# A change to a kernel

A Trainium2 kernel in raw Bass. Each change is traced through the code before it is run; then its result is given, and at the end why.

## The inputs

From the reference program:

~~~python
D_MODEL = 1024
BATCH = 1
SEQ = 256
DEPTH = 2
N_MIXERS = 4
N_HEADS = 8
HEAD_DIM = D_MODEL // N_HEADS
ROPE_THETA = 10000.0
Q_BLOCK = 128
HG_CHUNK = 64
DA_HALF = HEAD_DIM // 2
NSA_GROUPS = 2
NSA_HPG = N_HEADS // NSA_GROUPS
CMP_BLOCK = 32
CMP_STRIDE = 16
SLC_BLOCK = 64
SLC_TOPK = 16
WINDOW = 512
NSA_Q_BLOCK = 64
D_FF = 2816
N_EXPERTS = 8
TOP_K = 2
D_FF_EXPERT = 3584
MOE_BLOCK = 128
LN_EPS = 1e-5
NEG = -1e30
FORCE = 1e9
DEEPNORM_ALPHA = (2 * DEPTH) ** 0.25
DEEPNORM_BETA = (8 * DEPTH) ** -0.25
N_A_LAYERS = DEPTH // 2
N_B_LAYERS = DEPTH - N_A_LAYERS
CONV_WIDTH = 31
N_HEADS_2 = 16
HEAD_DIM_2 = D_MODEL // N_HEADS_2
D_FF_2 = 4 * D_MODEL
D_PLE = 256
EPS = 1e-6
NEG_BIG = -1e30
_drawn_inputs = setup_inputs
def setup_inputs(seed=0):
    out = dict(first_inputs(seed))
    for name, value in second_inputs(seed + 1).items():
        if name != "x":
            out[name + "_2"] = value
    return out
def setup_inputs(seed=0):
    import zlib
    import numpy as np
    out = dict(_drawn_inputs(seed))
    spreads = {}
    factors = {'hg_lb': 8.0,
     'hg_norm_g': 8.0,
     'da_norm_g': 8.0,
     'mix_norm_2': 3.388,
     'conv_b_pw1_2': 8.0,
     'conv_b_dw_2': 4.07,
     'conv_ln_g_2': 3.149,
     'conv_ln_b_2': 8.0,
     'conv_b_pw2_2': 2.697,
     'kv_norm_2': 6.17,
     'ple_norm_2': 8.0}
    for name, (base, spread) in spreads.items():
        noise = np.random.default_rng([zlib.crc32(name.encode()), seed]).standard_normal(out[name].shape)
        drawn = base * np.exp(spread * noise) if base else spread * noise
        out[name] = __import__('jax').numpy.asarray(drawn.astype(out[name].dtype))
    for name, factor in factors.items():
        out[name] = (out[name] * factor).astype(out[name].dtype)
    return out
~~~

## The kernel

This version passes the check below. Parts that the changes do not touch are left out, as marked.

~~~python
import math
from contextlib import ExitStack
import numpy as np
import concourse.bass as bass
from concourse import mybir
P = 128
D = 1024
SEQ = 256
NB = SEQ // P
KT = D // P
NH = 8
DEPTH = 2
W = 512
HALF = W // 2
D_FF, D_FFE = 2816, 3584
NE = 8
# ... lines 17 to 23 left out
RING = 3
RAW = 7
SPLITS = 3
CH = KT * W
MAX_EXTRA = SEQ * 2 // (P + 1)
F32 = mybir.dt.float32
F32R = mybir.dt.float32r
I32 = mybir.dt.int32
# ... lines 32 to 38 left out
C_KEY = C_IOTA + P
C_EVAL = C_KEY + NE
C_ONES = C_EVAL + NE
C_END = C_ONES + P
# ... lines 43 to 92 left out
        self.used = self.sums = 0
# ... lines 94 to 142 left out
def _program(nc, t, ctx):
    def sb(name, shape, dt=F32):
        return ctx.enter_context(nc.sbuf_tensor(name, shape, dt))
    def sem(name):
        return ctx.enter_context(nc.semaphore(name))
    acc = ctx.enter_context(nc.psum_tensor("acc", [P, 4, W], F32))
# ... lines 149 to 152 left out
    cst = sb("cst", [P, C_END])
# ... lines 154 to 161 left out
    wh = sb("wh", [P, SPLITS, CH // 2], F32R)
# ... lines 163 to 165 left out
    arena = sb("arena", [P, 5, 2 * D])
# ... lines 167 to 180 left out
    lam = sb("lam", [P, 4 * 64 + 8])
# ... lines 182 to 185 left out
    rt = few_rows[:, :].rearrange("p (i b n) -> p i b n", i=16, b=NB)
    ex = lam[:, 0:8 * NE].rearrange("p (i n) -> p i n", i=8)
    slot = sb("slot", [P, NB, NE + MAX_EXTRA])
    gate = sb("gate", [P, NB, NE + MAX_EXTRA])
# ... lines 190 to 209 left out
    flat = lambda a: a.rearrange("p a b -> p (a b)")
# ... lines 211 to 218 left out
    hgS = [a.rearrange("p (s n) -> p s n", s=8)[:, 0:NS] for a in (flat(half[:, :, :]), lf[:, 0, :])]
# ... lines 220 to 223 left out
    at_s = arena[:, 0, 0:D].rearrange("p (i c n) -> p i c n", i=2, c=2)
    at_p = arena[:, 0, D:2 * D].rearrange("p (i c n) -> p i c n", i=2, c=2)
    HALF_ROWS = [slice(0, 64), slice(64, P)]
    qz = [as_cm(a) for a in (qT_, spare)]
    kz = [kT, as_cm(rows)]
    BIAS_ROWS = [slice(64, 65), slice(0, 1)]
    ident_r, mask_r = (pe_parts[:, 1, i * P:(i + 1) * P] for i in range(2))
    xgh, xgl = xTh[:, :, 0:P], xTl[:, :, 0:P]
    y = as_tm(arena[:, 0, :])
    give_banks = [acc[:, 2, :], acc[:, 3, :], up[:, 0, :], up[:, 1, :]]
# ... lines 234 to 239 stand in the diff
    give = arena[:, 2, 2 * P:4 * P].rearrange("p (b n) -> p b n", b=NB)
    pickT = hTl[:, 1, 0:2 * P]
    PADC = CONV - 1
    uT = flat(arena[:, 0:2, :])[:, 0:KT * (SEQ + PADC)].rearrange("p (k n) -> p k n", k=KT)
    cT = as_cm(arena[:, 2, :])
    ctm = as_tm(arena[:, 3, :])
# ... lines 246 to 248 left out
    diag = arena[:, 3, :].rearrange("p (i n) -> p i n", i=DIAGS)
    EARLY = 6
    squares = arena[:, 3, D:2 * D]
    vec_rows = arena[0:10 * KT, 2, D:D + P]
    wdw_rows = arena[0:CONV, 0, D:2 * D]
    p_tm = [arena[:, 0, i * W:(i + 1) * W].rearrange("p (b n) -> p b n", b=NB) for i in range(DEPTH)]
    p_T = [half[:, i, :].rearrange("p (k n) -> p k n", k=2) for i in range(DEPTH)]
    p_w = [arena[:, i, :].rearrange("p (k n) -> p k n", k=2) for i in (1, 3)]
    p_out = arena[:, 4, :]
    p_kept = nc.dram_tensor("ple_rows", (DEPTH, P, 2 * D), F32, kind="Internal").ap()
# ... lines 259 to 298 left out
    EU = D_FFE // W
    before_moe = len(pl.halves)
    assert before_moe % SPLITS == 0
    c_after = pl.chunk
    FIRST, PASS = 4, 6 * EU
    LAST = NE - 1
    assert PASS % RAW == 0 and PASS % SPLITS == 0
    def counter(reg, first):
        def at(per, plus):
# ... lines 308 to 313 stand in the diff
            eng.wait_ge(s, n)
    T_cv = pl.take_turns(4)
# ... lines 316 to 322 left out
    after = []
# ... lines 324 to 374 left out
        sem(n) for n in ("ple_in", "ple_weights", "ple_turned", "ple_copied", "ple_product", "ple_out", "ple_kept", "ple_rows"))
# ... lines 376 to 390 left out
        sem(n) for n in ("hg_decay", "hg_exp", "hg_scaled", "hg_scores", "hg_masked", "hg_out", "hg_square", "hg_gated"))
    at_S, at_sm, at_e, at_w, at_T, at_Te, at_O, at_sq, at_og = (
        sem(n) for n in ("at_scores", "at_masked", "at_exp", "at_weights", "at_turned", "at_copied", "at_out",
                         "at_square", "at_kept"))
    s_hn = sem("s_hn")
    s_hid_hi, s_hid = sem("hidden_high"), sem("hidden_low")
    s_last = sem("last_squares")
# ... lines 398 to 404 stand in the diff
    f_L, f_T, f_A, f_D, f_C, f_CT, f_ct = (
        sem(n) for n in ("f_logits", "f_turned", "f_act", "f_vec", "f_sum", "f_sumT", "f_sumT_sb"))
# ... lines 407 to 422 left out
    told_by = {"used": s_used, "up": s_up, "acc": s_acc}
# ... lines 424 to 426 left out
        at = tile % 2 * SEQ
# ... lines 428 to 446 left out
    def _(sp):
        ld = lambda out, in_, s: sp.dma_start(out, in_).then_inc(s, 16)
        kp = lambda w: w.rearrange("(k p) n -> p k n", p=P)
        def wait_part(c, part):
            if RING <= c < c_after or c >= c_after + RING:
                before = (c - RING, part)
                sp.wait_ge(s_lo, (pl.halves.index(before) if before in pl.halves else pl.last_half[c - RING]) + 1)
# ... lines 454 to 503 left out
        def load_half(at, t_, p, w, k, cols_, n, waits=True):
            x = half_no(t_, p)
            if waits:
                sp.wait_ge(moe["lo"], at(PASS, x + 1))
# ... lines 508 to 512 left out
        def load_down(at, t_, p, w, u):
            for part in (1, 0) if u == 0 else (0, 1):
                load_half(at, t_, p + part, w, u * W + part * HALF, slice(0, D), 2, waits=u > 0 or part == 1)
        def expert(at, e, following):
            gate_w, up_w, down_w = (weight(n, e) for n in ("moe_w_gate", "moe_w_up", "moe_w_down"))
            if following is not None:
                following = [weight(n, following) for n in ("moe_w_gate", "moe_w_up")]
            for t_ in range(1, EU + 1):
                if t_ < EU:
                    load_gate_up(at, t_, (gate_w, up_w), t_)
                elif following is not None:
                    load_gate_up(at, t_, following, 0)
                load_down(at, t_, 4 if t_ < EU or following is not None else 0, down_w, t_ - 1)
        sp.wait_ge(s_lo, before_moe)
        load_gate_up(counter(0, 0), 0, [weight(n, 0) for n in ("moe_w_gate", "moe_w_up")], 0)
# ... lines 528 to 531 left out
        with sp.If(n_extra > 0):
            with sp.Fori(0, n_extra) as j:
                e, following = (sp.value_load(extra_i[0:1, bass.ds(j + x, 1)], min_val=0, max_val=NE - 1) for x in range(2))
# ... lines 535 to 537 left out
        for i in range(4):
            if i < RING:
                sp.wait_ge(moe["lo"], counter(n_extra, NE)(PASS, RAW - 5 + 2 * i))
# ... lines 541 to 571 left out
    def _(pool):
# ... lines 573 to 583 left out
        with nc.allow_non_contiguous_dma(reason="small parameters"):
# ... lines 585 to 590 left out
            def clear_halves(before):
                for c in range(2):
                    nc.gpsimd.memset(qz[c][HALF_ROWS[1 - c], :, :], 0.0).then_inc(s_qz, 1)
                    pool.wait_ge(s_qz, before + c + 1)
# ... lines 595 to 614 left out
            def link(ins):
                nonlocal chain
                chain += 1
                ins.then_inc(p_ch, 1)
                pool.wait_ge(p_ch, chain)
            def total(out, a):
                for n in (4, 2):
                    link(nc.gpsimd.tensor_tensor(a[..., 0:n], a[..., 0:n], a[..., n:2 * n], ALU.add))
                link(nc.gpsimd.tensor_tensor(out, a[..., 0:1], a[..., 1:2], ALU.add))
# ... lines 624 to 629 left out
            w2 = slot[:, :, 0:NE]
# ... lines 631 to 636 left out
            link(nc.gpsimd.tensor_copy(extra[:, 0:1], cst[:, C_EVAL + LAST:C_EVAL + NE]))
            for j in range(MAX_EXTRA):
                oh, wk = ex[:, 2, :], rt[:, 12]
                ohw = oh.unsqueeze(1).broadcast_to([P, NB, NE])
                link(nc.gpsimd.tensor_scalar(oh, rank, float(j + 1), None, ALU.is_equal))
                link(nc.gpsimd.tensor_tensor(oh, oh, over, ALU.mult))
                link(nc.gpsimd.tensor_tensor(ex[:, 3, :], oh, cst[:, C_EVAL:C_EVAL + NE], ALU.mult))
                total(extra[:, 1 + j:2 + j], ex[:, 3, :])
                link(nc.gpsimd.tensor_tensor(wk, w2, ohw, ALU.mult))
                total(slot[:, :, NE + j:NE + j + 1], wk)
                link(nc.gpsimd.tensor_scalar(slot[:, :, NE + j], slot[:, :, NE + j], -1.0 * P, None, ALU.add))
                link(nc.gpsimd.tensor_tensor(wk, gate[:, :, 0:NE], ohw, ALU.mult))
# ... lines 649 to 654 stand in the diff
                pool.wait_ge(moe["row_no"], at(1, 0))
                nc.gpsimd.indirect_dma_start(fetched, None, kept[:, :], bass.IndirectOffsetOnAxis(row_no[:, 0:1], 0)).then_inc(moe["fetched"], 16)
# ... lines 657 to 663 stand in the diff
            load_rows(t["conv_b_pw2_2"][0])
            pool.wait_ge(s_ppe, 8)
            pool.dma_start(p_kept[1], p_out).then_inc(s_pk, 16)
# ... lines 667 to 673 left out
    def _(act):
        f = nc.scalar.activation
        chain = 0
        def link(ins):
            nonlocal chain
            chain += 1
            ins.then_inc(a_ch, 1)
            act.wait_ge(a_ch, chain)
        def copy_turn(t_, out, in_):
            act.wait_ge(s_T, t_ + 1)
            f(out, in_, ACT.Copy).then_inc(s_Te, 1)
# ... lines 685 to 690 left out
        def split(n=1):
            nonlocal nsplit
            for _ in range(n):
# ... lines 694 to 697 left out
                if q == 0:
                    act.wait_ge(s_first, 16)
                    f(wh[:, 0, 0:D], raw_half(0)[:, 0:D], ACT.Copy).then_inc(s_qh, 1)
                    act.wait_ge(s_second, 16)
                    f(wh[:, 0, D:2 * D], raw_half(0)[:, D:2 * D], ACT.Copy).then_inc(s_hi, 1)
# ... lines 703 to 709 left out
                f(wh[:, q % SPLITS, :], raw_half(q), ACT.Copy).then_inc(s_hi, 1)
                nsplit += 1
        def turn_hi(tt, out, in_, **kw):
            act.wait_ge(s_T, tt + 1)
            f(out, in_, ACT.Copy, **kw).then_inc(s_Th, 1)
# ... lines 715 to 746 left out
        def layer_norms(turned=None, between=None, gain=None, bias=LN_BIAS):
# ... lines 748 to 762 left out
        def ple_out(n):
            act.wait_ge(s_pp, n + 1)
            f(p_out[:, n % 4 * W:(n % 4 + 1) * W], (acc[:, 0, :], acc[:, 1, :], up[:, 1, :], acc[:, 0, :])[n] if n < 4 else acc[:, n - 4, :],
              ACT.Copy).then_inc(s_ppe, 1)
# ... lines 767 to 784 left out
        for i, c in enumerate(HG_CHUNKS):
# ... lines 786 to 803 left out
            if i == 6:
                act.wait_ge(s_lbA, 1 + NB)
                f(lf_first[0], lf[:, :, 0:HALF], ACT.Copy).then_inc(hg_fh, 1)
# ... lines 807 to 816 left out
            if i == 3:
                act.wait_ge(s_big, 16)
                for b in range(NB):
                    f(lev[b][:, :, :], big[:, H_LEV + (1 - b) * P:H_LEV + (1 - b) * P + 2 * W].rearrange("p (a n) -> p a n", a=2),
                      ACT.Copy).then_inc(hg_lev, 1)
        act.wait_ge(s_lbA, 1 + 2 * NB)
        act.wait_ge(s_up, g_hg + 8 * NB)
        for n in range(NH * NB + 3):
            if n == 1:
                f(lfh[:, :, HALF:W], lf[:, :, HALF:W], ACT.Copy).then_inc(hg_fh, 1)
            elif 2 <= n < 2 + NB:
                f(lfh[:, n - 2, W:D], lf[:, n - 2, W:D], ACT.Copy).then_inc(hg_fh, 1)
# ... lines 829 to 832 left out
            if 3 <= n < NH * NB + 3:
# ... lines 834 to 836 left out
                if b == 0:
                    f(hgX, hg_cross, ACT.Copy).then_inc(hg_x, 1)
# ... lines 839 to 845 left out
        def mlp(g0, ts, gate, width, down_halves, scale=None, after_turns=None, by_block=False):
# ... lines 847 to 867 left out
        for w, w_hi in ((wr, wrh), (wf, wfh)):
            f(w_hi[:, :, :], w[:, :, :], ACT.Copy).then_inc(s_wh, 1)
# ... lines 870 to 872 left out
        f(lam[:, 256:258], lam[:, 256:258], ACT.Exp).then_inc(s_lbA, 1)
        split(1)
        for c in range(6):
# ... lines 876 to 882 left out
            if c == 1:
                act.wait_ge(s_cst, 16)
                for part, src in ((ident_r, ident), (mask_r, causal[:, P:2 * P])):
                    f(part, src, ACT.Copy).then_inc(at_mask, 1)
# ... lines 887 to 896 left out
        for n in range(NA + 3):
            if n < NA:
                exps(n, n % NB, 0, pair_bank(n), 4)
            if 1 <= n <= NA:
# ... lines 901 to 903 left out
                f(half[:, m % 2, 0:w], tp[:, m % 2, 0:w], ACT.Copy).then_inc(at_Te, 1)
# ... lines 905 to 913 left out
        for i in range(DEPTH):
            f(half[:, i, :], up[:, i, :], ACT.Copy).then_inc(s_pTe, 1)
# ... lines 916 to 926 left out
        def split_half(at, t_, p):
            x = half_no(t_, p)
            act.wait_ge(m_ready[x % RAW], at(PASS // RAW * 16, 16 * (x // RAW + 1)))
            if x >= SPLITS:
                freed_by, n = (("up", t_), ("used", 3 * t_ - 1), ("down", t_ - 1), ("used", 3 * t_), ("gate", t_ + 1),
                               ("used", 3 * t_ + 1))[p]
                if x < 2 * SPLITS + 1 and isinstance(at(1, 0), int):
                    freed_by, n = {3: ("used", 1), 4: ("gate", 1), 5: ("used", 2), 6: ("up", 1)}[x]
                act.wait_ge(moe[freed_by], at({"used": 3 * EU}.get(freed_by, EU), n) if x >= FIRST else n)
            f(wh[:, x % SPLITS, :], raw[:, x % RAW, :], ACT.Copy).then_inc(moe["hi"], 1)
        def gathered(at, q):
            act.wait_ge(moe["gath"], at(2, q + 1))
            f(xgh[:, 4 * q:4 * q + 4, :], acc[:, 2 + q, :].rearrange("p (k n) -> p k n", k=4), ACT.Copy).then_inc(moe["xgh"], 1)
        def turned_hidden(at, t_):
            act.wait_ge(moe["T"], at(EU, t_))
            f(hTh[:, 0, :], tp[:, 0, :], ACT.Copy).then_inc(moe["Th"], 1)
        def gate_act(at, t_):
# ... lines 944 to 958 stand in the diff
                    split_half(at, t_, 0)
                    split_half(at, t_, 1)
                turned_hidden(at, t_)
                if down:
                    split_half(at, t_, 4)
# ... lines 964 to 971 stand in the diff
                    split_half(at, t_, 5)
                for q in range(2):
                    if t_ == EU - 1 and following is not None:
                        if q == 0:
                            act.wait_ge(moe["up"], at(EU, EU))
                        gathered(following, q)
                    if t_ < EU - 1 or following is not None:
                        split_half(at, t_ + 1, q)
        start = counter(0, 0)
        split_half(start, 0, 0)
        act.wait_ge(s_turned_in, 1)
        f(vecs[:, :, :], tp[:, 0, 0:10 * KT].rearrange("p (a k) -> p a k", k=KT), ACT.Copy).then_inc(s_vecs, 1)
        f(wdw[:, :, :], tp[:, 1, 0:KT * CONV].rearrange("p (k j) -> p k j", j=CONV), ACT.Copy).then_inc(s_vecs, 1)
        act.wait_ge(s_gap, 1)
        f(rt[:, 7, :, 0:1], rt[:, 7, :, 0:1], ACT.Sigmoid).then_inc(s_rp, 1)
# ... lines 987 to 991 left out
        split_half(start, 0, 2)
        split_half(start, 0, 3)
# ... lines 994 to 1002 stand in the diff
            with act.Fori(0, n_extra) as j:
                expert(counter(j, LAST), counter(j, LAST - 1), counter(j, NE))
        expert(counter(n_extra, LAST), counter(n_extra, LAST - 1), None)
        last_split = len(pl.halves)
        final = counter(n_extra, LAST)
        warm_up(ACT.Sqrt)
        act.wait_ge(moe["down"], final(EU, EU - 1))
        split(1)
        act.wait_ge(moe["used"], final(3 * EU, 3 * EU))
        split(1)
        expert_out(final)
# ... lines 1014 to 1028 left out
        def diagonals(xs):
            for x in xs:
# ... lines 1031 to 1034 left out
                f(diag[:, x % DIAGS, :], ident, ACT.Copy, scale=wdw[:, CV_PE[x // CONV], x % CONV:x % CONV + 1]).then_inc(cv_diag, 1)
# ... lines 1036 to 1058 left out
        for x, (b, q) in enumerate(COLUMNS):
# ... lines 1060 to 1068 left out
                f(xTh[:, 4 * q:4 * q + 4, b * P:(b + 1) * P], stage[:, tt % 2, :].rearrange("p (k n) -> p k n", k=4),
                  ACT.Copy).then_inc(s_Th, 1)
        split(2)
        for i, d in enumerate(after):
            if i == 1:
# ... lines 1074 to 1077 left out
                for c in range(4):
                    split()
                    if c == 1:
                        act.wait_ge(s_ncz, 1)
                        act.wait_ge(f_L, 1)
                        f(few[0:NH2, :], acc[0:NH2, 3, 0:SEQ], ACT.Copy).then_inc(s_few, 1)
# ... lines 1084 to 1101 left out
                f(ncT[0:NH2, :], acc[0:NH2, 1, 0:SEQ], ACT.Copy, scale=-1.0).then_inc(f_ct, 1)
# ... lines 1103 to 1116 left out
                for n in range(NA + 2):
                    if n < NA:
                        exps(n, n % NB, NA, at_s[:, n % 2], 2)
                    if 1 <= n <= NA:
# ... lines 1121 to 1123 left out
                        f(half[:, m % 2, 0:w], tp[:, m % 2, 0:w], ACT.Copy).then_inc(at_Te, 1)
# ... lines 1125 to 1138 left out
            def squared(u, x):
# ... lines 1140 to 1143 left out
                f(hidden_pair(u, x)[0], stage[:, x, :], ACT.Copy).then_inc(s_hid_hi, 1)
# ... lines 1145 to 1206 left out
        for b in range(NB):
            act.wait_ge(s_r, NB * H_FIN + b + 1)
            f(o[:, b, 0:W], o[:, b, 0:W], ACT.Copy, scale=row_scale[b]).then_inc(s_finA, 1)
    @block.vector
    def _(dve):
        V = nc.vector
        chain = 0
        def link(ins):
            nonlocal chain
            chain += 1
            ins.then_inc(d_ch, 1)
            dve.wait_ge(d_ch, chain)
# ... lines 1219 to 1307 left out
        turned = 0
        def wait_turn():
            nonlocal turned
            turned += 1
            dve.wait_ge(s_Th, turned)
        def turn_lo(out, hi, in_):
            wait_turn()
            V.tensor_tensor(out, in_, hi.bitcast(F32), ALU.subtract).then_inc(s_Te, 1)
        def to_channels(t0, gain=None, src=None, order=BLOCKS, places=range(2 * NB), parts=(xTh, xTl)):
            for i in places:
# ... lines 1318 to 1320 left out
                hi, lo = (x[:, at[0], at[1]] for x in parts)
# ... lines 1322 to 1330 left out
        dve.sem_inc(moe["lo"], RAW)
        dve.sem_inc(moe["added"], 4)
# ... lines 1333 to 1355 left out
        for i, c in enumerate(HG_CHUNKS):
            if i < 7:
                split()
            for b in range(NB):
# ... lines 1360 to 1379 left out
                else:
                    V.tensor_tensor(o[:, b, (c - 6) * W:(c - 5) * W].rearrange("p (j n) -> p j n", n=P),
                                    hf.rearrange("p (j n) -> p j n", n=P),
                                    gn[:, :].unsqueeze(1).broadcast_to([P, 4, P]), ALU.mult).then_inc(s_st, 1)
                last_turn[g % 2] = t_hg[s] if t_hg[s] is not None else last_turn[g % 2]
            e3 = lb_cols
            if i == 2:
# ... lines 1387 to 1391 left out
                V.tensor_tensor(lb_diag, ident.unsqueeze(1).broadcast_to([P, KT, P]),
                                e3[:, 3, :].unsqueeze(2).broadcast_to([P, KT, P]), ALU.mult).then_inc(lb_D, 1)
            if i < 7:
                split()
            if i == 0:
# ... lines 1397 to 1401 left out
                V.tensor_tensor(e3[:, 0:3, :], e3[:, 0:3, :], e3[:, 3:4, :].broadcast_to([P, 3, KT]), ALU.subtract).then_inc(s_lbD, 1)
# ... lines 1403 to 1435 left out
        def head_norms(k):
            dve.wait_ge(s_hn, k + 1)
            link(V.reciprocal(rs[:, :, :], rs[:, :, :]))
            for b in range(NB):
                ob = o[:, b, :].rearrange("p (j n) -> p j n", n=P)
                V.tensor_tensor(ob, ob, rs[:, b, :].unsqueeze(2).broadcast_to([P, NH, P]), ALU.mult).then_inc(s_norm, 1)
# ... lines 1442 to 1445 left out
        layer_norm(accb, A_HG, turned=T_ff, between=split)
# ... lines 1447 to 1488 left out
        layer_norm(accb, A_FF, turned=T_da)
# ... lines 1490 to 1570 left out
        layer_norm(accb, A_DA, turned=T_moe)
        dve.wait_ge(s_rl, 2)
        L, one1, one2, w1, w2, tot, G = (rt[:, i] for i in range(7))
# ... lines 1574 to 1595 left out
        link(V.tensor_tensor(gate[:, :, 0:NE], G, w1, ALU.add))
        dve.wait_ge(s_rl, 3)
        link(V.tensor_tensor(slot[:, :, 0:NE], tot, up[:, 1, 0:NB * NE].rearrange("p (b n) -> p b n", b=NB), ALU.mult))
        def split_half(at, t_, p):
            x = half_no(t_, p)
            dve.wait_ge(moe["hi"], at(PASS, x + 1))
            V.tensor_tensor(wl[:, x % SPLITS, :], raw[:, x % RAW, :], wh[:, x % SPLITS, :].bitcast(F32),
                            ALU.subtract).then_inc(moe["lo"], 1)
        def choose(column):
# ... lines 1605 to 1610 stand in the diff
        def gathered(at, q):
            dve.wait_ge(moe["xgh"], at(2, q + 1))
            V.tensor_tensor(xgl[:, 4 * q:4 * q + 4, :], acc[:, 2 + q, :].rearrange("p (k n) -> p k n", k=4),
                            xgh[:, 4 * q:4 * q + 4, :].bitcast(F32), ALU.subtract).then_inc(moe["xg"], 1)
        def turned_hidden(at, t_):
            dve.wait_ge(moe["Th"], at(EU, t_))
            V.tensor_tensor(hTl[:, 0, :], tp[:, 0, :], hTh[:, 0, :].bitcast(F32), ALU.subtract).then_inc(moe["Te"], 1)
        def gate_times_up(at, t_):
            dve.wait_ge(moe["act"], at(EU, t_ + 1))
# ... lines 1620 to 1647 stand in the diff
                turned_hidden(at, t_)
                if down:
                    split_half(at, t_, 4)
                split_half(at, t_, down + 1)
                if t_ == 5 and by_dma:
                    dve.wait_ge(moe["row"], following(1, 0))
                    V.tensor_copy(row_f[:, :], acc[:, 2, 0:1]).then_inc(moe["row_f"], 1)
                if t_ == EU - 1 and following is not None:
                    for q in range(2):
                        gathered(following, q)
                        split_half(at, t_ + 1, q)
                    gate_times_up(at, t_)
                elif t_ < EU or following is not None:
                    gate_times_up(at, t_)
                    if t_ < EU - 1 or following is not None:
                        for q in range(2):
                            split_half(at, t_ + 1, q)
        start = counter(0, 0)
        choose(slice(0, 1))
        split_half(start, 0, 0)
        dve.wait_ge(s_rl, 4)
        link(V.tensor_scalar(ex[:, 0, :], tp[:, 1, 0:NE], float(P), None, ALU.is_gt))
        dve.sem_inc(s_over, 1)
        for q in range(2):
            gathered(start, q)
        for p in range(1, 4):
            split_half(start, 0, p)
# ... lines 1675 to 1684 stand in the diff
            with dve.Fori(0, n_extra) as j:
                expert(counter(j, LAST), counter(j, LAST - 1), counter(j, NE), bass.ds(j + NE, 1))
        final = counter(n_extra, LAST)
        expert(final, counter(n_extra, LAST - 1), None, None)
# ... lines 1689 to 1702 stand in the diff
            for k in tiles:
                src = uT[:, k, j:j + SEQ]
                if j == 0:
# ... lines 1706 to 1767 left out
        for i, d in enumerate(after):
            if i == 1:
# ... lines 1770 to 1819 left out
                for n in range(NA + 3):
# ... lines 1821 to 1837 left out
                    if 3 <= n:
# ... lines 1839 to 1844 left out
                        V.tensor_tensor(o[:, b, j * P:(j + 1) * P].rearrange("p (c n) -> p c n", c=2),
                                        acc[:, m % 2, 0:P].rearrange("p (c n) -> p c n", c=2),
                                        a.unsqueeze(2).broadcast_to([P, 2, HD2]), ALU.mult).then_inc(at_og, 1)
# ... lines 1848 to 1869 left out
            def low(u, x):
                hi, lo = hidden_pair(u, x)
                dve.wait_ge(s_st, d["g_ff"] + NB * u + x + 1)
                dve.wait_ge(s_hid_hi, hidden_no(i, u, x))
                V.tensor_tensor(lo, stage[:, x, :], hi.bitcast(F32), ALU.subtract).then_inc(s_hid, 1)
# ... lines 1875 to 1960 left out
    def _(pe):
# ... lines 1962 to 2003 left out
        def half_products(out, b, w, part, start=True, second=None, first_block=None, before_low=None):
            hi, lo = (a[:, :, b * P:(b + 1) * P] for a in (xTh, xTl)) if b > 0 or first_block is None else first_block
# ... lines 2006 to 2123 left out
        def mlp(g0, ts, t0, tiles, down_halves, enter=None, order=BLOCKS, before_last=None, inside_last=None):
            units = len(ts) // NB
            def down(u, b, q, w, x, ready, inside=None):
# ... lines 2127 to 2344 left out
        def gather(at):
            pe.wait_ge(moe["picked"], at(1, 1))
            for q in range(2):
# ... lines 2348 to 2351 left out
                ins.then_inc(moe["gath"], 1)
        def number_rows(at):
# ... lines 2354 to 2356 left out
            ins.then_inc(moe["row"], 1)
        def turn_fetched(at):
            pe.wait_ge(moe["fetched"], at(16, 0))
            pe.wait_ge(moe["row_f"], at(1, 0))
            for q in range(2):
                for k in range(4):
                    ins = nc.tensor.transpose(acc[:, 2 + q, k * P:(k + 1) * P], fetched[:, (4 * q + k) * P:(4 * q + k + 1) * P], ident)
                ins.then_inc(moe["gath"], 1)
        def high_ready(at, t_, p, n):
            x = half_no(t_, p)
            pe.wait_ge(moe["hi"], at(PASS, x + 1))
            return [w[:, x % SPLITS, :].rearrange("p (k n) -> p k n", k=n) for w in (wh, wl)]
        def low_ready(at, t_, p):
            pe.wait_ge(moe["lo"], at(PASS, RAW + half_no(t_, p) + 1))
        def gate_up(at, t_, i, part, experts=None):
# ... lines 2372 to 2384 left out
        def gate_products(at, t_, experts=None):
            wait_count(pe, moe["act"], at(EU, t_))
            for part in range(2):
                gate_up(at, t_, 0, part, experts).then_inc(moe["gate" if part else "used"], 1)
        def up_products(at, t_):
            for part in range(2):
                gate_up(at, t_, 1, part).then_inc(moe["up" if part else "used"], 1)
        def turn_hidden(at, t_):
            pe.wait_ge(moe["st"], at(EU, t_))
            wait_count(pe, moe["Te"], at(EU, t_ - 1))
# ... lines 2395 to 2404 stand in the diff
                          for k in range(2) for n in range(2)]
                for k, n, t_k, c_ in places:
                    mm(acc[:, n, :], hTh[:, 0, t_k], w_hi[:, k, c_], start=t_ == 1 and part == 0 and k == 0, stop=False)
                if part == 0:
                    pe.wait_ge(moe["Te"], at(EU, t_))
                for k, n, t_k, c_ in places:
                    mm(acc[:, n, :], hTl[:, 0, t_k], w_hi[:, k, c_], start=False, stop=False)
                low_ready(at, t_, p + part)
                for k, n, t_k, c_ in places:
# ... lines 2414 to 2431 stand in the diff
                turn_hidden(at, t_)
# ... lines 2433 to 2460 stand in the diff
            with pe.Fori(0, n_extra) as j:
# ... lines 2462 to 2470 stand in the diff
            return lambda x: pe.wait_ge(s_h, 2 * NB * stage + x + 1)
        def turn_ready(t0, stage, places, order=BLOCKS):
# ... lines 2473 to 2475 left out
        def enter_cv(b, part):
            if part == 0:
# ... lines 2478 to 2488 stand in the diff
                    keep_busy(acc[:, 3, :], 5)
        def taps(i):
# ... lines 2491 to 2519 left out
        for i, d in enumerate(after):
# ... lines 2521 to 2609 left out
            def down(u, b, q, w, x, inside=None):
# ... lines 2611 to 2658 left out
USED = ["x", "hg_w_in", "hg_lb", "hg_norm_g", "hg_w_out", "da_w_in", "da_lam", "da_norm_g", "da_w_out",
# ... lines 2660 to 2664 left out
def declare(nc, inputs):
    arrays, t = {}, {}
    consts, hg_tables = constant_table()
    given = {n: inputs[n] for n in USED} | {"consts": consts, "hg_tables": hg_tables, "headrow": head_rows()}
# ... lines 2669 to 2681 left out
~~~

## The check

Each version is built for the chip and then run in the instruction-level simulator with its race detector on. The run must end, and the outputs must be finite and agree with the reference within bounds. A version can fail by a data race, a semaphore race, a deadlock, NaN or inf, wrong values, a read of memory that it has not written, or a refusal by the build. The simulator fills memory that was never written with NaN and refuses most reads of bytes that still belong to an earlier tile.

## Change 1, to the kernel above

~~~diff
--- before.py
+++ after.py
@@ -234,6 +234,15 @@
     kept = nc.dram_tensor("kept_rows", (SEQ, D), F32, kind="Internal").ap()
     row_f, row_no = lam[:, 261:262], extra_i[:, 2 + MAX_EXTRA:3 + MAX_EXTRA]
     fetched = arena[:, 4, 0:D]
+    STORED = NE - 2
+    expert_rows = nc.dram_tensor("expert_rows", (STORED * P, D), F32, kind="Internal").ap()
+    back = [arena[:, 4, b * D:(b + 1) * D] for b in range(NB)]
+    out_rows = arena[:, 2, D:2 * D]
+    back_no = lam[:, 160:160 + 2 * NB].bitcast(I32)
+    back_f, back_w = (lam[:, 64 + i * 2 * NB:64 + (i + 1) * 2 * NB].rearrange("p (c b) -> p c b", c=2) for i in range(2))
+    in_block, place, chosen, wk_back = (lam[:, 80 + i * NB * NE:80 + (i + 1) * NB * NE].rearrange("p (b n) -> p b n", b=NB)
+                                        for i in range(4))
+    stored_e, first_row = (lam[:, 144 + i * NE:144 + (i + 1) * NE] for i in range(2))
     token_no = lam[:, 262:262 + NB]
     yeh, yel = xTh[:, :, P:2 * P], xTl[:, :, P:2 * P]
     pick = arena[:, 2, 0:2 * P].rearrange("p (b n) -> p b n", b=NB)
@@ -308,6 +317,8 @@
             n = first * per + plus
             return n if isinstance(reg, int) else reg * per + n
         return at
+    def late(at):
+        return lambda per, plus: at(per, plus - STORED * per)
     half_no = lambda t, p: FIRST + 6 * (t - 1) + p if t else p
     def wait_count(eng, s, n):
         if not isinstance(n, int) or n > 0:
@@ -398,7 +409,9 @@
     s_h, s_sq, s_ms, s_rt, s_r = (sem(n) for n in ("rows_ready", "squared", "mean_square", "root", "row_scale"))
     s_rl, s_rp, s_ra, s_rd = sem("router_logits"), sem("router_places"), sem("router_act"), sem("router_done")
     moe = {n: sem(f"moe_{n}") for n in ("picked", "given", "gath", "xgh", "xg", "turned", "pickT", "gate", "up", "act", "st", "T", "Th", "Te",
-                                      "hi", "lo", "used", "down", "yeh", "yel", "give", "added", "row", "row_f", "row_no", "fetched")}
+                                      "hi", "lo", "used", "down", "yeh", "yel", "give", "added", "row", "row_f", "row_no", "fetched",
+                                      "out", "stored", "folded")}
+    s_back = [sem(f"rows_back{b}") for b in range(NB)]
     m_ready = [sem(f"moe_ready{r}") for r in range(RAW)]
     cv_dw, cv_n = sem("conv_done"), sem("conv_normed")
     cv_diag, cv_tap, cv_sum = sem("conv_diagonals"), sem("conv_taps"), sem("conv_sums")
@@ -649,6 +662,21 @@
                 total(gate[:, :, NE + j:NE + j + 1], wk)
             link(nc.gpsimd.tensor_copy(extra_i[:, 0:2 + MAX_EXTRA], extra[:, :]))
             pool.sem_inc(s_rd, 1)
+            each = lambda a: a.unsqueeze(1).broadcast_to([P, NB, NE])
+            evals = cst[:, C_EVAL:C_EVAL + NE]
+            link(nc.gpsimd.tensor_scalar(in_block, w2, P + 0.5, None, ALU.is_lt))
+            link(nc.gpsimd.tensor_scalar(stored_e, evals, STORED - 0.5, None, ALU.is_lt))
+            link(nc.gpsimd.tensor_tensor(in_block, in_block, each(stored_e), ALU.mult))
+            link(nc.gpsimd.tensor_scalar(first_row, evals, float(P), None, ALU.mult))
+            link(nc.gpsimd.tensor_tensor(place, w2, each(first_row), ALU.add))
+            for c in range(2):
+                link(nc.gpsimd.tensor_tensor(chosen, in_block, rt[:, 1 + c], ALU.mult))
+                link(nc.gpsimd.tensor_tensor(wk_back, chosen, place, ALU.mult))
+                total(back_f[:, c, :].unsqueeze(2), wk_back)
+                link(nc.gpsimd.tensor_tensor(wk_back, chosen, gate[:, :, 0:NE], ALU.mult))
+                total(back_w[:, c, :].unsqueeze(2), wk_back)
+            link(nc.gpsimd.tensor_scalar(back_f, back_f, -1.0, 0.0, ALU.add, ALU.max))
+            link(nc.gpsimd.tensor_copy(back_no, flat(back_f)))
             def fetch(at):
                 pool.wait_ge(moe["row_f"], at(1, 0))
                 nc.gpsimd.tensor_copy(row_no[:, :], row_f[:, :]).then_inc(moe["row_no"], 1)
@@ -657,7 +685,18 @@
             pool.wait_ge(s_kept, 16 * NB)
             pool.wait_ge(s_pk, 16)
             for n in range(1, NE):
+                if n > 1:
+                    pool.wait_ge(moe["out"], n - 1)
+                    pool.dma_start(expert_rows[(n - 2) * P:(n - 1) * P, :], out_rows).then_inc(moe["stored"], 16)
+                    pool.wait_ge(moe["stored"], 16 * (n - 1))
                 fetch(counter(0, n))
+            pool.wait_ge(moe["gath"], 2 * NE)
+            for c in range(2):
+                for b in range(NB):
+                    if c > 0:
+                        pool.wait_ge(moe["folded"], b + 1)
+                    nc.gpsimd.indirect_dma_start(back[b], None, expert_rows[:, :],
+                                                 bass.IndirectOffsetOnAxis(back_no[:, NB * c + b:NB * c + b + 1], 0)).then_inc(s_back[b], 16)
             pool.wait_ge(s_rows_free, 4)
             load_rows(t["conv_b_pw1_2"][0][0:D], t["conv_b_pw1_2"][0][D:2 * D])
             pool.wait_ge(s_rows_free, 5)
@@ -944,15 +983,18 @@
             act.wait_ge(moe["gate"], at(EU, t_ + 1))
             wait_count(act, moe["st"], at(EU, t_))
             f(half[:, 0, :], up[:, 0, :], ACT.Silu).then_inc(moe["act"], 1)
+        def store_out(at):
+            act.wait_ge(moe["down"], at(EU, EU))
+            f(out_rows, flat(acc[:, 0:2, :]), ACT.Copy).then_inc(moe["out"], 1)
         def expert_out(at):
             act.wait_ge(moe["down"], at(EU, EU))
             f(yeh, acc[:, 0:2, :].rearrange("p a (k n) -> p (a k) n", n=P), ACT.Copy, scale=gs[:, 0:1]).then_inc(moe["yeh"], 1)
-        def expert(at, before, following):
+        def expert(at, before, following, stores=False, gives=True):
             for t_ in range(1, EU + 1):
                 if t_ < EU or following is not None:
                     split_half(at, t_, 2)
                     if t_ == 1 and before is not None:
-                        expert_out(before)
+                        (store_out if stores else expert_out)(before)
                     split_half(at, t_, 3)
                 down = 4 if t_ < EU or following is not None else 0
                 if not down:
@@ -964,8 +1006,8 @@
                     gate_act(at, t_)
                 if t_ == 3 and before is None:
                     f(y, h[:, :, :], ACT.Copy, scale=ALPHA).then_inc(s_y, 1)
-                if t_ == 5:
-                    act.wait_ge(moe["turned"], at(1, 1))
+                if t_ == 5 and gives:
+                    act.wait_ge(moe["turned"], late(at)(1, 1))
                     f(pickT, tp[:, 1, 0:2 * P], ACT.Copy)
                     f(gs[:, :], tp[:, 1, 2 * P:2 * P + 1], ACT.Copy).then_inc(moe["pickT"], 1)
                 if down:
@@ -994,9 +1036,10 @@
         gate_act(start, 0)
         for p in range(2):
             split_half(start, 1, p)
-        expert(start, None, counter(0, 1))
-        with act.Fori(0, LAST - 1) as i:
-            expert(counter(i, 1), counter(i, 0), counter(i, 2))
+        expert(start, None, counter(0, 1), gives=False)
+        with act.Fori(0, STORED - 1) as i:
+            expert(counter(i, 1), counter(i, 0), counter(i, 2), stores=True, gives=False)
+        expert(counter(0, STORED), counter(0, STORED - 1), counter(0, LAST), stores=True)
         act.wait_ge(s_rd, 1)
         n_extra = act.value_load(extra_i[0:1, 1 + MAX_EXTRA:2 + MAX_EXTRA], min_val=0, max_val=MAX_EXTRA)
         with act.If(n_extra > 0):
@@ -1605,6 +1648,7 @@
             for b in range(NB):
                 ins = V.tensor_scalar(pick[:, b, :], iota, slot[:, b, column], None, ALU.is_equal)
             ins.then_inc(moe["picked"], 1)
+        def weigh(column):
             for b in range(NB):
                 ins = V.tensor_scalar(give[:, b, :], iota, slot[:, b, column], gate[:, b, column], ALU.is_equal, ALU.mult)
             ins.then_inc(moe["given"], 1)
@@ -1620,28 +1664,45 @@
             dve.wait_ge(moe["up"], at(EU, t_ + 1))
             V.tensor_tensor(stage[:, 0, :], half[:, 0, :], up[:, 1, :], ALU.mult).then_inc(moe["st"], 1)
         def expert_out(at):
-            dve.wait_ge(moe["yeh"], at(1, 1))
+            dve.wait_ge(moe["yeh"], late(at)(1, 1))
             V.scalar_tensor_tensor(yel, acc[:, 0:2, :].rearrange("p a (k n) -> p (a k) n", n=P), gs[:, 0:1], yeh.bitcast(F32),
                                    ALU.mult, ALU.subtract).then_inc(moe["yel"], 1)
         def add(at, n, bank):
-            dve.wait_ge(moe["give"], at(4, n + 1))
-            dve.wait_ge(moe["added"], at(4, n + 1))
+            dve.wait_ge(moe["give"], late(at)(4, n + 1))
+            dve.wait_ge(moe["added"], late(at)(4, n + 1))
             yb = y[:, n // 2, (n % 2) * W:(n % 2 + 1) * W]
             V.tensor_tensor(yb, yb, bank, ALU.add).then_inc(moe["added"], 1)
-        def expert(at, before, following, column, by_dma=False):
+        def fold(x, before):
+            c, b = x // NB, x % NB
+            dve.wait_ge(moe["added"], late(before)(4, 8 if x else 4))
+            if x >= NB:
+                dve.wait_ge(moe["folded"], x - 1)
+            dve.wait_ge(s_back[b], 16 * (c + 1))
+            V.scalar_tensor_tensor(y[:, b, :], back[b], back_w[:, c, b:b + 1], y[:, b, :], ALU.mult, ALU.add).then_inc(moe["folded"], 1)
+        FOLDS = {(2, 3): 0, (5, 2): 1, (6, 2): 2, (6, 3): 3}
+        def expert(at, before, following, column, by_dma=False, stores=False, gives=True, own=None):
             for t_ in range(1, EU + 1):
-                adds = before is not None and t_ in (3, 4)
+                adds = before is not None and not stores and t_ in (3, 4)
                 if t_ < EU or following is not None:
                     for p in (2, 3):
                         split_half(at, t_, p)
-                        if p == 2 and t_ == 1 and before is not None:
+                        if p == 2 and t_ == 1 and before is not None and not stores:
                             expert_out(before)
                         if adds:
                             n = 2 * (t_ - 3) + p - 2
+                            if n == 0 and following is None:
+                                dve.wait_ge(moe["folded"], 1)
                             add(before, n, acc[:, 2 + n % 2, :])
+                        if following is None and (t_, p) in FOLDS:
+                            fold(FOLDS[t_, p], before)
+                        if p == 2 and t_ == 2 and own is not None:
+                            weigh(own)
                         if p == 2 and t_ == 5 and following is not None:
-                            dve.wait_ge(moe["turned"], at(1, 1))
+                            if gives:
+                                dve.wait_ge(moe["turned"], late(at)(1, 1))
                             choose(column)
+                            if gives:
+                                weigh(column)
                 down = 4 if t_ < EU or following is not None else 0
                 if not down:
                     split_half(at, t_, 0)
@@ -1675,10 +1736,12 @@
         split_half(start, 1, 0)
         gate_times_up(start, 0)
         split_half(start, 1, 1)
-        expert(start, None, counter(0, 1), slice(1, 2), by_dma=True)
+        expert(start, None, counter(0, 1), slice(1, 2), by_dma=True, gives=False)
         dve.wait_ge(s_y, 1)
-        with dve.Fori(0, LAST - 1) as i:
-            expert(counter(i, 1), counter(i, 0), counter(i, 2), bass.ds(i + 2, 1), by_dma=True)
+        with dve.Fori(0, STORED - 1) as i:
+            expert(counter(i, 1), counter(i, 0), counter(i, 2), bass.ds(i + 2, 1), by_dma=True, stores=True, gives=False)
+        expert(counter(0, STORED), counter(0, STORED - 1), counter(0, LAST), slice(LAST, NE), by_dma=True, stores=True,
+               own=slice(STORED, LAST))
         dve.wait_ge(s_rd, 1)
         n_extra = dve.value_load(extra_i[0:1, 1 + MAX_EXTRA:2 + MAX_EXTRA], min_val=0, max_val=MAX_EXTRA)
         with dve.If(n_extra > 0):
@@ -1689,14 +1752,15 @@
         last_split = len(pl.halves)
         split(2)
         expert_out(final)
+        dve.wait_ge(moe["folded"], 2 * NB)
         for n in range(2):
             add(final, n, give_banks[n])
         dve.wait_ge(s_vecs, 2)
         def add_second():
             for n in range(2, 4):
                 add(final, n, give_banks[n])
-            dve.wait_ge(moe["added"], final(4, 8))
-        dve.wait_ge(moe["added"], final(4, 6))
+            dve.wait_ge(moe["added"], late(final)(4, 8))
+        dve.wait_ge(moe["added"], late(final)(4, 6))
         layer_norm(y, turned=T_cv, between=add_second, gain=0, halves=True)
         row_scales(H_CV)
         def tap(j, tiles):
@@ -2395,10 +2459,13 @@
             for k in range(4):
                 ins = nc.tensor.transpose(tp[:, 0, k * P:(k + 1) * P], stage[:, 0, k * P:(k + 1) * P], ident)
             ins.then_inc(moe["T"], 1)
-        def down_products(at, t_, p, before):
+        def down_products(at, t_, p, before, stores):
             pe.wait_ge(moe["Th"], at(EU, t_))
             if t_ == 1 and before is not None:
-                pe.wait_ge(moe["yel"], before(1, 1))
+                if stores:
+                    pe.wait_ge(moe["out"], before(1, 1))
+                else:
+                    pe.wait_ge(moe["yel"], late(before)(1, 1))
             for part in range(2):
                 w_hi, w_lo = high_ready(at, t_, p + part, 2)
                 places = [(k, n, slice((2 * part + k) * P, (2 * part + k + 1) * P), slice(n * W, (n + 1) * W))
@@ -2414,18 +2481,18 @@
                     ins = mm(acc[:, n, :], hTh[:, 0, t_k], w_lo[:, k, c_], start=False, stop=t_ == EU and part == 1 and k == 1)
                 ins.then_inc(moe["down" if part else "used"], 1)
         def give_back(at, b, banks):
-            pe.wait_ge(moe["pickT"], at(1, 1))
+            pe.wait_ge(moe["pickT"], late(at)(1, 1))
             for n, bank in enumerate(banks):
                 mm(bank, pickT[:, b * P:(b + 1) * P], yeh[:, 4 * n:4 * n + 4, :], start=True, stop=False)
                 mm(bank, pickT[:, b * P:(b + 1) * P], yel[:, 4 * n:4 * n + 4, :], start=False, stop=True).then_inc(moe["give"], 1)
         def turn_choice(at):
-            pe.wait_ge(moe["given"], at(1, 1))
+            pe.wait_ge(moe["given"], late(at)(1, 1))
             for b in range(NB):
                 nc.tensor.transpose(tp[:, 1, b * P:(b + 1) * P], pick[:, b, :], ident)
             for b in range(NB):
                 ins = mm(tp[:, 1, 2 * P:2 * P + 1], give[:, b, :], ones[:, 0:1], start=(b == 0), stop=(b == NB - 1))
             ins.then_inc(moe["turned"], 1)
-        def expert(at, before, following, by_dma=False):
+        def expert(at, before, following, by_dma=False, stores=False, gives=True):
             for t_ in range(1, EU + 1):
                 if t_ < EU or following is not None:
                     gate_products(at, t_, following if t_ == EU else None)
@@ -2433,28 +2500,27 @@
                 if t_ < EU or following is not None:
                     up_products(at, t_)
                 if t_ == 5 and by_dma:
-                    if before is not None:
-                        pe.wait_ge(moe["added"], before(4, 8))
                     number_rows(following)
                 if t_ == EU - 1 and by_dma:
                     turn_fetched(following)
-                down_products(at, t_, 4 if t_ < EU or following is not None else 0, before)
-                if t_ in (2, 3) and before is not None:
+                down_products(at, t_, 4 if t_ < EU or following is not None else 0, before, stores)
+                if t_ in (2, 3) and before is not None and not stores:
                     if t_ == 3:
-                        pe.wait_ge(moe["added"], before(4, 6))
+                        pe.wait_ge(moe["added"], late(before)(4, 6))
                     give_back(before, t_ - 2, give_banks[0:2])
-                if t_ == 4:
+                if t_ == 4 and gives:
                     turn_choice(at)
                 if t_ == 5 and following is not None and not by_dma:
-                    pe.wait_ge(moe["added"], before(4, 8))
+                    pe.wait_ge(moe["added"], late(before)(4, 8))
                     gather(following)
         start = counter(0, 0)
         gather(start)
         gate_products(start, 0, start)
         up_products(start, 0)
-        expert(start, None, counter(0, 1), by_dma=True)
-        with pe.Fori(0, LAST - 1) as i:
-            expert(counter(i, 1), counter(i, 0), counter(i, 2), by_dma=True)
+        expert(start, None, counter(0, 1), by_dma=True, gives=False)
+        with pe.Fori(0, STORED - 1) as i:
+            expert(counter(i, 1), counter(i, 0), counter(i, 2), by_dma=True, stores=True, gives=False)
+        expert(counter(0, STORED), counter(0, STORED - 1), counter(0, LAST), by_dma=True, stores=True)
         pe.wait_ge(s_rd, 1)
         n_extra = pe.value_load(extra_i[0:1, 1 + MAX_EXTRA:2 + MAX_EXTRA], min_val=0, max_val=MAX_EXTRA)
         with pe.If(n_extra > 0):
@@ -2462,9 +2528,9 @@
                 expert(counter(j, LAST), counter(j, LAST - 1), counter(j, NE))
         final = counter(n_extra, LAST)
         expert(final, counter(n_extra, LAST - 1), None)
-        pe.wait_ge(moe["added"], final(4, 4))
+        pe.wait_ge(moe["added"], late(final)(4, 4))
         keep_busy(acc[:, 3, :], 9)
-        pe.wait_ge(moe["yel"], final(1, 1))
+        pe.wait_ge(moe["yel"], late(final)(1, 1))
         for b in range(NB):
             give_back(final, b, give_banks[2 * b:2 * b + 2])
         def rows_ready(stage):
@@ -2478,11 +2544,11 @@
                 if b == 0:
                     for n in range(2):
                         ple_product(1, 0, n, acc[:, n, :])
-                    pe.wait_ge(moe["added"], final(4, 5))
+                    pe.wait_ge(moe["added"], late(final)(4, 5))
                     ple_product(1, 1, 0, acc[:, 2, :])
                 turn_ready(T_cv, H_CV, BLOCK[b])
                 if b == 0:
-                    pe.wait_ge(moe["added"], final(4, 6))
+                    pe.wait_ge(moe["added"], late(final)(4, 6))
                     ple_product(1, 1, 1, acc[:, 3, :])
                 else:
                     pe.wait_ge(s_ppe, 8)
~~~

### Trace

1. Hunks in order.
- Setup: STORED=6, DRAM `expert_rows` (768 x 1024), `back` = arena 4 halves, `out_rows` = arena 2 upper half, and scratch in `lam` 64..164.
- `late(at)` subtracts six experts from a count.
- Semaphores out, stored, folded and two `s_back`.
- Pool: index and weight arithmetic, stores before fetches, four indirect reads back.
- Act: `store_out`; its loop is cut to 5 trips plus one peeled expert.
- DVE: `choose` split from `weigh`, folds added, adds skipped while storing.
- PE: out/yel choice, give and turn skipped, one `added` wait removed, late counts.

2. Expert numbering. Expert 0 is peeled. `Fori(0, STORED - 1)` gives i=0..4, so at=1..5, before=0..4, following=2..6. The peeled call is at=6, before=5, following=7. Extras start at `counter(j, LAST)`=7+j, and the final one is 7+n_extra. All three engines use the same split. Columns: expert 0 chooses 1, the loop chooses i+2=2..6, expert 6 chooses 7, and extras choose j+8. Every expert still has one choose.

3. Counts of out and stored. `store_out(before)` runs at t_=1 of experts 1..6, so out reaches 6. Pool at n=2 waits out 1 and writes rows 0..127; at n=4 it waits out 3 and writes rows 256..383; at n=7 it waits out 6 and writes rows 640..767. All 768 rows are written. PE before overwriting acc 0,1 waits `before(1,1)`: 1 in expert 1, 3 in expert 3, 6 in expert 6. These match.

4. Can act overwrite `out_rows` while the previous store still reads it? `store_out` waits only for down. Take store_out(1) in expert 2. Before it, act passed `gathered(following, q)` in expert 1, which waits gath for expert 2. PE raises that after fetched, whose DMA Pool issues only after `pool.wait_ge(moe["stored"], 16)`. The overwrite is therefore ordered, and the same chain covers experts 3..6. The full 16 per store means landed data, as the Trainium skill's DMA page states. `vec_rows` shares arena 2 at D:D+P; act passed `s_turned_in` before its first store, so the turned rows were already consumed.

5. Late counts. turned, given, pickT, yeh, yel, give and added now first move for expert 6. given: `weigh(own)` at t_=2 of expert 6 gives 1; `weigh(column)` at t_=5 gives 2. turn_choice(6) waits late(1,1)=1, and turn_choice(7) waits 2. DVE's second weigh waits turned 1, so `give` is not overwritten under PE. Extra j: at=7+j waits turned j+2, consistent. added starts at 4; expert 7's adds take it to 8, and `gather(following)` waits 8. For final, give_back of before waits pickT n_extra+1, and final itself n_extra+2. Adds in the tail need give 4(n_extra+1)+n+1, which is what PE produces.

6. Is `pick` safe without the turned wait in experts 0..5? The start pick is read by gather. DVE later passes `gathered(start, q)`, which follows gath through xgh, so choose(1) comes after that read. A later pick is read by number_rows; DVE waits `row` before copying row_f, then reaches the next choose. For expert 6 the pick written in expert 5 is intact at t_=4 and is followed on DVE by `given`, which PE awaits.

7. The removed `pe.wait_ge(moe["added"], before(4, 8))` guarded acc bank 2 against unread give results. In experts 1..6 no give_back runs, so no add reads that bank. The remaining readers are gathered and row_f. turn_fetched waits row_f. The wait that gate products place on xg sits in the left-out body of gate_up. Expert 0 already ran number_rows without the added wait.

8. Pool arithmetic. `w2` holds one-based places: choice overflow is a place above P, and extras subtract P. `in_block` keeps places up to 128 and experts 0..5. It is multiplied by `rt[:, 1 + c]`, named one1/one2 by DVE. place = w2 + 128e; minus 1 gives rows 0..767. An unchosen or unstored choice gives -1, raised to 0, with weight 0; row 0 is finite. Expert 5, place 128 gives 767, in range. `total` halves 8 columns to one, with output [P,2,1]. back_f flattened is c*NB+b, the index used. Every step passes through `link`, so the Trainium skill's warning that consecutive Pool instructions are no barrier between cores is met. No operand is in PSUM. Whether left-out lines alter one1 or one2 later is not shown.

9. `lam` overlap: ex 0..63, back_f and back_w 64..71, blocks 80..143, stored_e and first_row 144..159, back_no 160..163. These are disjoint, and 256..263 is untouched. back_no is written as int32 by tensor_copy before the indirect DMAs. DVE reads back_w only after s_back, issued after those links.

10. Is arena 4 free for `back`? back[0] is `fetched`. Pool waits gath 16, i.e. expert 7's transposes are done. The upper half belonged to p_out, stored under `s_pk` 16. Later ple_out writes p_out again. PE's product for it follows `yel` final, which DVE issues after the four folds on its FIFO queue. Tail adds also wait `folded` 4. No writer comes between in the printed lines.

11. Folds, EU=7, all in final. Fold 0 at (2,3) waits added 4n_extra+4, so earlier adds are complete; then add n=0 waits folded 1 before touching y block 0. Fold 1 at (5,2) waits added +8. Fold 2 at (6,2) waits folded 1 and s_back[0] 32; fold 3 at (6,3) waits folded 2 and s_back[1] 32. Pool reissues into back[0] after folded 1 and into back[1] after folded 2, so one DMA is in flight per s_back. The same-engine reads of y thus carry completion waits, which the Trainium skill's VectorE page requires.

12. Cycle check: Pool needs gath 16 from expert 6, before any fold. Fold 0 needs only Pool's first read. PE's added 6 wait in final needs adds that follow fold 0. Fold 2 needs Pool after fold 0; fold 3 needs Pool after fold 1, already issued at (5,2). No loop closes. The delayed `load_rows` feeds the convolution, which comes later.

13. Mathematics: stored rows are acc unscaled in a*W+n order, equal to y's column order; back_w applies the gate once. Experts 6, 7 and extras keep gs and give_back. Overflowing tokens are excluded by in_block and served by extras, so nothing is counted twice. `scalar_tensor_tensor` has its SBUF inputs at partition 0. The five added semaphores stand against the 256 on the core, of which some are reserved; the existing total cannot be formed.

14. Weighing: no fault was found. The riskiest new access is act rewriting `out_rows`, closed by `pool.wait_ge(moe["stored"], 16 * (n - 1))` ahead of the fetch that feeds gath. Remaining doubt lies in left-out users of arena 4, `lam` and the semaphore total. The forecast is a pass.

Verdict before the run: it passes the check (chance of passing: 83 in 100).

### Result

The version failed with a data race.

~~~text
RaceCondition: Single-core race (core 0)
WRITE(wh) without proper synchronization with prior op READ(wh) which is PE instruction #5606, but this WRITE is only synchronized with PE instructions through #5601.
Prior Instruction I-12337 :  PE Matmult out=[dt.float32@acc_set:[[2048, 128], [1, 512]]] in=[dt.float32r@wh_set:[[6144, 128], [1, 512]], dt.float32r@hTl_set+256:[[1024, 128], [1, 128]]] start_tensor_calc=False stop_tensor_calc=False tile_size=(128, 128) tile_position=(0, 0) 
Current Instruction I-2777 : ACT Activation wait:S[moe_up]>=43 out=[dt.float32r@wh_set:[[6144, 128], [1, 2048]]] in=[dt.float32@raw_set+12288:[[14336, 128], [1, 2048]], 0, 1, 0] func=ActivationFunctionType.Copy  update:S[moe_hi]++1
~~~

## Trying a fix

ACT's write to `wh` waits only for `moe_up` 43. Source offset 12288 is raw slot 6, so this is half 6, `split_half(at, 1, 2)`; 43 is 6*EU+1, so it is expert 6. The start-up table gives `6: ("up", 1)` to any `at` with integer counts. Peeling `expert(counter(0, STORED), ...)` made expert 6's counts integers too. PE issues the up product counted 43 in expert 5 at `t_ == EU`, before that turn's `down_products`. Its part 1 reads slot 0, as `hTl` offset 256 shows. The ordinary `("down", t_ - 1)` waits for 42, which covers that read. The table must be confined to expert 0, where no earlier down product exists. `wait_count` also tests for integers, but only by value, and is sound.

~~~diff
--- before.py
+++ after.py
@@ -970,5 +970,5 @@
                 freed_by, n = (("up", t_), ("used", 3 * t_ - 1), ("down", t_ - 1), ("used", 3 * t_), ("gate", t_ + 1),
                                ("used", 3 * t_ + 1))[p]
-                if x < 2 * SPLITS + 1 and isinstance(at(1, 0), int):
+                if x < 2 * SPLITS + 1 and isinstance(at(1, 0), int) and at(1, 0) == 0:
                     freed_by, n = {3: ("used", 1), 4: ("gate", 1), 5: ("used", 2), 6: ("up", 1)}[x]
                 act.wait_ge(moe[freed_by], at({"used": 3 * EU}.get(freed_by, EU), n) if x >= FIRST else n)
~~~

Only `counter(0, 0)` now takes the start-up table. Expert 6 waits for down 42, which PE raises after the last read of slot 0 in expert 5 and before anything that needs the new half, so no cycle arises. Register counts stop at the type test and are never compared. No semaphore or storage is added. The remaining risk is a later fault in expert 6, the folds or left-out lines, which this race hid. Chance of passing: 80 in 100.

The patched version passed the check.

The run no longer reports the race, and the check found no later fault; a chip did not run it. The patch cures the fault. The start-up table still serves expert 0, and the stores, the folds and the peeled expert all stay. It gives up only the early overwrite that caused the race, and the printed code shows no other place to mend.

## Why change 1 failed

A wait that frees a buffer slot has to cover the slot's last reader. Before the change `start` was the only int counter passed to `split_half`, so the type test singled out the first expert. On Act, `counter(0, 1)` was passed only as `following`. The report shows the write to `wh` ordered only after PE instructions that precede the read, so a chip could multiply by overwritten weights. `wl` was likely exposed too, since DVE's `split_half` waits only for `hi`.

The trace in hindsight. Step 2 saw the peeled call at expert 6 and stopped at "All three engines use the same split". It assumed that a counter with an int register acts like one with a loop register. No step visited `split_half` on Act, although its body is printed and tests `isinstance(at(1, 0), int)`. Counting PE's `up` increments, one from the start plus seven in each of experts 0 to 5, would have shown the wait to be too early.

Step 14 placed the remaining doubt in arena 4, `lam` and the semaphore total, and named `out_rows` as the riskiest access. None of these is the reported fault, and the patched version passed without touching them. The counts in steps 3, 5 and 11 hold on recount; they concern `out`, the late counts and the folds, while the fault lies in an old wait selected by a changed counter type.

To carry over. When a change peels a trip from a hardware loop and passes a constant counter, look in every helper that receives it for tests such as `isinstance(at(1, 0), int)`, and recompute the wait chosen for that trip against the last reader of the slot.
